# A change to a kernel

A Trainium2 kernel in raw Bass. Each change is traced through the code before it is run; then its result is given, and at the end why.

## The inputs

From the reference program:

~~~python
D_MODEL = 2048
BATCH = 1
SEQ = 256
DEPTH = 1
HEAD_DIM = 128
SB_HEADS = 8
DSA_HEADS = 8
IDX_HEADS = 16
IDX_DIM = 64
TOPK_MAX = 256
D_FF = 5632
CONV_WIDTH = 3
Q_BLOCK = 128
ROPE_THETA = 10000.0
NORM_EPS = 1e-6
N_MOD = 6
SB_WIDTH = SB_HEADS * HEAD_DIM
DSA_WIDTH = DSA_HEADS * HEAD_DIM
IDX_Q_WIDTH = IDX_HEADS * IDX_DIM
IN_SPLIT_SIZES = (SB_WIDTH, SB_WIDTH, SB_WIDTH, DSA_WIDTH, DSA_WIDTH, DSA_WIDTH,
                  IDX_Q_WIDTH, IDX_DIM, IDX_HEADS, D_MODEL, D_MODEL)
IN_WIDTH = 3 * SB_WIDTH + 3 * DSA_WIDTH + IDX_Q_WIDTH + IDX_DIM + IDX_HEADS + 2 * D_MODEL
N_META = 16
CONV_W = D_MODEL // 2
N_CONV_GROUPS = 16
CONV_K = 3
RWKV_W = D_MODEL // 2
HEAD_N = 64
N_RWKV_HEADS = RWKV_W // HEAD_N
DECAY_LORA = 96
AAA_LORA = 96
GATE_LORA = 256
FFN_K = 3
RMS_EPS = 1e-6
GN_EPS = 64e-5
DECAY_SCALE = math.exp(-0.5)
CONV_COLS = 3 * CONV_W
RWKV_COLS = 3 * RWKV_W + DECAY_LORA + AAA_LORA + GATE_LORA
IN_COLS = CONV_COLS + RWKV_COLS
def setup_inputs(seed=0):
    out = dict(first_inputs(seed))
    for name, value in second_inputs(seed + 1).items():
        if name != "x":
            out[name + "_2"] = value
    return out
def setup_inputs(seed=0):
    import zlib
    import numpy as np
    out = dict(_drawn_inputs(seed))
    spreads = {}
    factors = {'conv_b': 4.674,
     'w_decay_up_2': 8.0,
     'a_up_2': 3.4,
     'k_k_2': 8.0,
     'ln_x_w_2': 2.995,
     'ln_x_b_2': 7.735}
    for name, (base, spread) in spreads.items():
        noise = np.random.default_rng([zlib.crc32(name.encode()), seed]).standard_normal(out[name].shape)
        drawn = base * np.exp(spread * noise) if base else spread * noise
        out[name] = jnp.asarray(drawn.astype(out[name].dtype))
    for name, factor in factors.items():
        out[name] = (out[name] * factor).astype(out[name].dtype)
    return out
~~~

## The kernel

This version passes the check below. Parts that the changes do not touch are left out, as marked.

~~~python
import math
from contextlib import ExitStack
import numpy as np
import concourse.bass as bass
from concourse import mybir
F32 = mybir.dt.float32
F32R = mybir.dt.float32r
I32 = mybir.dt.int32
ACT = mybir.ActivationFunctionType
ALU = mybir.AluOpType
AX = mybir.AxisListType.X
P = 128
D = 2048
WORK = 18432
KD = D // P
T = 256
META = 16
NT = META + T
F = 5632
KF = F // P
HD = 128
IDX_HEADS = 16
IDX_D = 64
# ... lines 24 to 34 left out
HALO = 2
UP_END = KF * T + 8 * NT + 4 * T + 8 * T
MIX_AT = META - HALO
CONV_AT = MIX_AT - HALO
NMIX = NT - MIX_AT
# ... lines 40 to 46 left out
BIG = 1e30
C = 64
NG = 5
# ... lines 50 to 54 left out
KW = W // P
LORA = 96
# ... lines 57 to 63 left out
LORA_OFF = RW_OFF + 3 * W
GD_OFF = LORA_OFF + 2 * LORA
# ... lines 66 to 92 left out
    at, where = 0, {}
# ... lines 94 to 98 left out
    count, before = [0] * NSLOT, {}
    for name, iters, units, slots, dmas in STREAM:
        before[name] = list(count)
# ... lines 102 to 105 left out
    count, before = 0, {}
    for name, iters, units, _, _ in STREAM:
        before[name] = count
# ... lines 109 to 116 left out
        self.eng, self.sem, self.base, self.i, self.per, self.n = eng, sem, 0, 0, 0, 0
# ... lines 118 to 152 left out
def build(nc, A, out):
    before, unit0 = landed_before(), units_before()
    with ExitStack() as ctx:
# ... lines 156 to 162 left out
        def sem(name):
            return ctx.enter_context(nc.semaphore(name))
        bank = ctx.enter_context(nc.psum_tensor("bank", [P, 8, 512], F32))
# ... lines 166 to 183 left out
        ones = sb("ones", [P, P])
# ... lines 185 to 195 left out
        epsc = sb("epsc", [P, 2])
# ... lines 197 to 201 left out
        gf_squared = sb("gf_squared", [P, KD])
# ... lines 203 to 216 left out
        def const(name):
            lo, hi = cw[name]
            return consts[:, lo:hi]
# ... lines 220 to 269 left out
        merge_read = [sem(f"merge_read{s}") for s in range(3)]
        rest_copied, joined = sem("rest_copied"), sem("joined")
# ... lines 272 to 279 stand in the diff
            sem(n) for n in ("kk_squared", "kk_summed", "kk_floored", "kk_rooted", "kk_inverse", "kk_spread", "kk_scaled"))
        cum_done, exps_done, feat_done, zeroed, nb_done, nb_ready, kb_done, kb_ready, nt_done, tt_set, g_set = (
            sem(n) for n in ("cum_done", "exps_done", "feat_done", "zeroed", "nb_done", "nb_ready", "kb_done", "kb_ready",
# ... lines 283 to 290 stand in the diff
            sem(n) for n in ("mean_raw", "centred", "y_squared", "y_normed", "gate_copied", "gate_tiles"))
        loraup_tiles, loraup_evac = sem("loraup_tiles"), sem("loraup_evac")
# ... lines 293 to 408 left out
        yconv, zr, lw, aa, kk, gd, mids, ecm, decay, reset, wdad, bs, cs, chs = carve(
# ... lines 410 to 417 left out
        R_AT, K_AT, V_AT, A_AT = KW, 2 * KW, 3 * KW, 6 * KW
        B_AT = 5 * KW
        NL0, NL1, KL0, KL1, XA, tB, tK, tV, G0, G1, TT0, TT1 = carve(
            (8, P), (8, P), (8, P), (8, P), (8, P), (512,), (512,), (512,), (8, C), (8, C), (8, C), (8, C), of=mats)
        NLs, KLs, Gs, TTs = (NL0, NL1), (KL0, KL1), (G0, G1), (TT0, TT1)
        W1, NM0, NM1, UM, QT, R2, yM, H1, Ep, rkr, Hg = carve(
# ... lines 424 to 429 left out
        def NL(g):
            return NLs[g % 2] if g else NL_meta
# ... lines 432 to 437 left out
        mixT, tok_squares = tiles[:, 2 * KW:4 * KW, :], tiles[:, 4 * KW:6 * KW, :]
        first_inverse = tiles[:, 4 * KW, 0:T]
        spare_const = consts[:, cw["past"][0]:cw["seen"][1]]
        per_token, per_token2 = spare_const[:, 0:NT], spare_const[:, NT:2 * NT]
        zt = bs
        halves_of_p = [slice(0, C), slice(C, P)]
        def combos(g):
            if g == 0:
                return [(i, i, None, e, e, 0) for i in range(KW) for e in range(2)]
            return [(4 * p + 2 * b + e, 2 * (g - 1) + p, 2 * b + s, e, s, META + P * b + C * s)
                    for p in range(2) for b in range(2) for s in range(2) for e in range(2)]
# ... lines 449 to 458 left out
        def hop_at(g, n):
            return 1 + (NG - 2) * (g - 1) + n
# ... lines 461 to 467 stand in the diff
            return x.rearrange("p a (b s t) -> p a b s t", b=2, s=2)[:, :, :, s, :]
        def of_head(m, h):
            return m.rearrange("p (q h) t -> p q h t", h=2)[:, :, h, :]
        def pick_heads(j):
            return const("pick")[:, 14 - 2 * j:14 - 2 * j + RH]
# ... lines 473 to 610 left out
        def load_root_table():
            n = norms["act"]
            nc.scalar.activation(root_table[:, n:n + 1], epsc[:, 0:1], ACT.Sqrt)
# ... lines 614 to 655 left out
        def _(pe):
# ... lines 657 to 890 left out
            def pair_of_tiles(phase, s, i, rhs, width, free, wide=False, between=None):
                for quarter in range(4):
                    quarter_of_pair(phase, s, 2 * s + quarter // 2, quarter, i, rhs, width, free, wide)
                    if between:
                        between(quarter)
            def token_sums(n):
# ... lines 897 to 907 stand in the diff
                def body(i):
                    def bank_free(q):
# ... lines 910 to 914 left out
                    if first(i):
                        for u in range(4):
# ... lines 917 to 922 stand in the diff
                        pair_of_tiles(phase, s, i, *src(s)[0:2], bank_free, wide=src(s)[2],
                                      between=turn_res if phase == "up2" and first(i) and s == 2 else None)
                        if phase == "up2" and first(i) and s == 2:
                            pe.wait_ge(turned_back, 8)
# ... lines 927 to 933 stand in the diff
                    for n in range(4):
                        t, f = quarter // 2, 4 * (quarter % 2 * 2 + b) + n
                        last = nc.tensor.transpose(bank[:, 6 + b, n * P:(n + 1) * P], x1[:, f, t * P:(t + 1) * P], const("ident"))
# ... lines 937 to 1032 left out
            rows = halves_of_p
            def mm(out_ap, a, b, start=True, stop=True):
                return nc.tensor.matmul(out_ap, a, b, start=start, stop=stop, skip_group_check=True)
# ... lines 1036 to 1055 left out
            def gram_nt(g, b0):
                for j, i, c, e, s, a in combos(g):
                    last = mm(bank[rows[s], b0 + j % 2, j // 2 * C:(j // 2 + 1) * C], stationary(A_AT, raM[:, :, 1, :], i, e, a, g),
                              stationary(B_AT, bM, i, e, a, g))
                    if g and e:
                        last = mm(bank[rows[crossed(g, e, s)], b0 + 1, (4 + j // 2) * C:(5 + j // 2) * C], stationary(B_AT, bM, i, e, a, g),
                                  stationary(A_AT, raM[:, :, 1, :], i, e, a, g))
                last.then_inc(nt_done, 1)
            def shared(r, b0, at, g, j, e):
                if g == 0:
                    return bank[rows[r], b0, head_cols(j)]
                return bank[rows[r], b0 + e, (at + j // 2) * C:(at + j // 2 + 1) * C]
            def to_tokens(g, b, src, pad, at=0, across=False):
                for j, i, c, e, s, a in combos(g):
                    last = mm(shared(crossed(g, e, s) if across else s, b, at, g, j, e), stationary(src, pad, i, e, a, g),
                              const("halves")[rows[e], :])
                last.then_inc(tok_done, 1)
# ... lines 1073 to 1078 stand in the diff
            def um(g):
                pe.wait_ge(xl_ready, g + 1)
                pe.wait_ge(g_ready, level_at(g, levels(g) - 1) + 1)
                if g:
                    pe.wait_ge(y_read, g)
                for j, i, c, e, s, a in combos(g):
                    at = rows[crossed(g, e, s)]
                    G = GG(g)[at, j, :]
# ... lines 1087 to 1093 stand in the diff
            def qt(g):
                pe.wait_ge(um_ready, 2 * g + 2)
                for j, i, c, e, s, a in combos(g):
                    last = mm(bank[rows[e], 6 + s, head_cols(j // 2)], UM[rows[s], j, C:P], tB[rows[s], head_cols(j)])
                last.then_inc(q_done, 1)
            def r2(g):
# ... lines 1100 to 1136 stand in the diff
                if n == 0:
                    pe.wait_ge(s_sum, g + 1)
                    pe.wait_ge(q_ready, g)
                    pe.wait_ge(h_ready, 1)
                else:
# ... lines 1142 to 1148 stand in the diff
                pe.wait_ge(h_ready, hop_at(g, NG - 2))
# ... lines 1150 to 1162 stand in the diff
                if l == 0:
                    pe.wait_ge(tt_set, g + 1)
                else:
                    pe.wait_ge(tt_ready, turn_at(g, l - 1) + 1)
# ... lines 1167 to 1173 stand in the diff
                    pe.wait_ge(g_set, g + 1)
                else:
                    pe.wait_ge(g_ready, n)
                if l < levels(g) - 1:
                    for j, i, c, e, s, a in combos(g):
# ... lines 1179 to 1184 stand in the diff
                last.then_inc(g_done, 1)
            def tokens_bk(g):
                if g < NG - 1:
                    pe.wait_ge(tt_set, g + 2)
                to_tokens(g, 3, B_AT, bM)
                to_tokens(g, 3, K_AT, kM, at=4)
            def tokens_va(g):
                pe.wait_ge(tok_ready, 4 * g + 2)
                to_tokens(g, 3, V_AT, vM)
                to_tokens(g, 3, A_AT, raM[:, :, 1, :], at=4, across=True)
# ... lines 1195 to 1206 left out
            pe.wait_ge(kb_ready, 1)
# ... lines 1208 to 1215 left out
            pe.wait_ge(tok_ready, 1)
            to_tokens(0, 5, A_AT, raM[:, :, 1, :])
            deepen(0, 1)
            pe.wait_ge(feat_done, 2)
            gram_nb(1)
            widen(0, 2)
            pe.wait_ge(nb_ready, 2)
# ... lines 1223 to 1280 stand in the diff
                    if j >= 3:
                        pe.wait_ge(centred, j - 2)
                    products(bank[:, j % 3, 0:NMIX], [(gup[:, k, j * P:(j + 1) * P], gd[:, k, MIX_AT:NT]) for k in range(2)])\
                        .then_inc(gate_tiles, 1)
            def means(js, at=0):
                for j in js:
                    pe.wait_ge(gate_copied, j + 1)
# ... lines 1288 to 1294 stand in the diff
            qt(h)
            r2(h)
            pe.wait_ge(y_read, NG - 1)
            means(range(3))
            sums(h)
# ... lines 1300 to 1355 left out
        def _(act):
# ... lines 1357 to 1367 left out
            def modulation(k):
                act.wait_ge(ada_used, 2 * k + 2)
                nc.scalar.activation(mod[:, 0, k:k + 1], mod[:, 0, k:k + 1], ACT.Identity, bias=param("b_ada", k))
                step(nc.scalar.activation(gain[:, 0, k:k + 1], mod[:, 1, k:k + 1], ACT.Identity, scale=param("g_mix", k),
                                          bias=mod[:, 2, k:k + 1]))
# ... lines 1373 to 1589 left out
            def up(s, i):
# ... lines 1591 to 1593 left out
                for t in range(2):
                    q = 2 * s + t
                    nc.scalar.activation(cv[:, q, 0:T], bank[:, q, T:2 * T], ACT.Copy).then_inc(rest_copied, 1)
                for t in range(2):
# ... lines 1598 to 1600 left out
                    nc.scalar.activation(cv[:, q, 0:T], us[:, q, :], ACT.Identity, scale=pcol("conv_w", 4 * KF + f),
                                         bias=pcol("conv_b", f)).then_inc(tap_done, 1)
# ... lines 1603 to 1610 left out
            nc.scalar.activation(hhi[:, :, 0:META], hT[:, :, 0:META], ACT.Copy).then_inc(h_meta, 1)
            by_rows_act("down", lambda u, i: [tile(actT, i * 4 + u)], (acted, KF))
            phase_end(act, 10, meet=False)
            def hand_raw(ready, src, dst, g, then=None):
                for f in range(KD):
                    act.wait_ge(tile_done, ready + f + 1)
                    nc.scalar.activation(dst(hhi, f), src(f), ACT.Copy, scale=g[:, f:f + 1]).then_inc(h_hi, 1)
                    nc.scalar.activation(dst(tok_squares, f), src(f), ACT.Square).then_inc(tok_squared, 1)
# ... lines 1619 to 1631 stand in the diff
                return x[:, f, MIX_AT:NT]
            nc.scalar.activation(tok_squares[:, :, 0:META], res[:, :, 0:META], ACT.Square)
# ... lines 1634 to 1637 left out
            def rkv(s, i):
                for t in range(2):
# ... lines 1640 to 1642 left out
                    act.wait_ge(z_ready, f + 1)
                    nc.scalar.activation(tile(zr, f), zt[:, t, :], ACT.Copy, scale=m).then_inc(own_done, 1)
# ... lines 1645 to 1649 left out
            def lora(s, i):
                for t, (dst, src, m) in enumerate(lora_parts[2 * s:2 * s + 2]):
                    act.wait_ge(z_ready, 3 * KW + 2 * s + t + 1)
                    nc.scalar.activation(dst, src, ACT.Copy, scale=m).then_inc(own_done, 1)
            linear_act("lora", lora)
            phase_end(act, 14, meet=False)
            def beside_conv2(k):
# ... lines 1657 to 1665 left out
                if 7 <= k < 7 + 2 * KW:
# ... lines 1667 to 1669 left out
                    nc.scalar.activation((lw, aa)[u][:, j, :], bank[:, 6 + (n + 1) % 2, 0:NT], ACT.Sigmoid,
                                         bias=param(("w0", "a0")[u], j)).then_inc(loraup_evac, 1)
# ... lines 1672 to 1686 left out
            def exps(g):
                if g > 1:
                    act.wait_ge(feat_done, g)
                two = slice(2 * (g - 1), 2 * g)
                nc.scalar.activation(Ep, cums[:, two, META:NT], ACT.Exp)
                nc.scalar.activation(cums[:, two, META:NT], cums[:, two, META:NT], ACT.Exp, scale=-1.0)
                nc.scalar.activation(lw[:, two, META:NT], lw[:, two, META:NT], ACT.Exp).then_inc(exps_done, 1)
            def copy_w1(g, l):
                n = level_at(g, l)
                act.wait_ge(w1_done, n + 1)
                if g == 0:
                    nc.scalar.activation(W1.rearrange("p a t -> p (a t)"), bank[:, 0, :], ACT.Copy).then_inc(w1_ready, 1)
                else:
                    nc.scalar.activation(by_head(W1), in_banks(0, 0), ACT.Copy).then_inc(w1_ready, 1)
            def copy_tokens(g, k):
                act.wait_ge(tok_done, 4 * g + (k // 2 * 2 + 2 if g else k + 1))
                to = XA[:, :, C:P] if k == 3 else (tB, tK, tV)[k].rearrange("p (j t) -> p j t", j=8)
                if g == 0:
                    ins = nc.scalar.activation(to, bank[:, (5, 6, 7, 5)[k], :].rearrange("p (j t) -> p j t", j=8), ACT.Copy)
                else:
                    ins = nc.scalar.activation(by_head(to), in_banks(3, k % 2 * 4), ACT.Copy)
                ins.then_inc(tok_ready, 1)
            def copy_xl(g):
                act.wait_ge(xl_done, g + 1)
                if g == 0:
                    nc.scalar.activation(XA[:, :, 0:C], bank[:, 3, :].rearrange("p (j t) -> p j t", j=8), ACT.Copy).then_inc(xl_ready, 1)
                else:
                    nc.scalar.activation(by_head(XA[:, :, 0:C]), in_banks(3, 0), ACT.Copy).then_inc(xl_ready, 1)
            def copy_um(g):
                if g == 0:
                    act.wait_ge(um_done, 2)
                    nc.scalar.activation(UM[:, :, 0:C], bank[:, 4, :].rearrange("p (j t) -> p j t", j=8), ACT.Copy).then_inc(um_ready, 2)
                    return
# ... lines 1720 to 1726 stand in the diff
                if g == 0:
                    nc.scalar.activation(yM[:, :, 0:META], bank[:, 6, :].rearrange("p (j t) -> p j t", j=8)[:, :, 0:META], ACT.Copy)\
                        .then_inc(y_read, 1)
                    return
                for s in range(2):
                    ins = nc.scalar.activation(by_slot(tiles[:, pairs_of(R_AT, g), META:NT], s),
                                               bank[:, 6 + s, 0:T].rearrange("p (a b t) -> p a b t", a=2, b=2), ACT.Copy)
                ins.then_inc(y_read, 1)
            all_read(act, "conv2")
            copy_w1(0, 0)
            exps(1)
            copy_tokens(0, 0)
            copy_tokens(0, 1)
            copy_w1(0, 1)
# ... lines 1741 to 1767 stand in the diff
                    nc.scalar.activation(y_gate[:, j, :], bank[:, j % 3, 0:NMIX], ACT.Copy).then_inc(gate_copied, 1)
            def square_y(js):
                for j in js:
                    act.wait_ge(centred, j + 1)
                    nc.scalar.activation(kk[:, j, MIX_AT:NT], y_tail[:, j, :], ACT.Square).then_inc(y_squared, 1)
            copy_xl(NG - 1)
# ... lines 1774 to 1784 left out
            nc.scalar.activation(y_heads, bank[0:RH, 2, 0:NMIX], ACT.Sqrt, scale=1.0 / RN, bias=epsc[0:RH, 1:2]).then_inc(kk_rooted, 1)
# ... lines 1786 to 1818 left out
            def up2(s, i):
                if s == 0 and not first(i):
                    act.wait_ge(evac["up2"], i * 8)
                if s % 2 == 0:
                    for t in range(2):
                        act.wait_ge(gate_scaled, i * 4 + (s + t + 1))
                        nc.scalar.activation(cv[:, 2 * s + t, 0:T], cv[:, 2 * s + t + 2, HALO:T + HALO], ACT.Copy,
                                             scale=pcol("conv_ffn", 4 * i + (s + t + 2 * KF))).then_inc(tap_done, 1)
# ... lines 1827 to 1849 left out
        def _(dve):
# ... lines 1851 to 2310 left out
            handed["dve"] += 1
            phase_end(dve, 10, meet=False)
# ... lines 2313 to 2319 stand in the diff
                    mine, second = per_token[:, META:NT], per_token2[:, 0:T]
# ... lines 2321 to 2327 stand in the diff
                step.settle()
            def scale_tokens(dst, src, f, waits=True):
                if waits:
                    dve.wait_ge(evac["rkv"], f - 1)
                nc.vector.tensor_tensor(dst, src, per_token[0:dst.shape[0], :], ALU.mult).then_inc(z_ready, 1)
# ... lines 2333 to 2427 left out
            def conv_taps(i):
# ... lines 2429 to 2439 left out
                for t in range(2):
                    f = i * 2 + t
                    dve.wait_ge(b_copied, i * 2 + (t + 1))
                    nc.vector.tensor_tensor(yconv[:, f, MIX_AT:NT], yconv[:, f, MIX_AT:NT], bs[:, t, HALO:NCONV], ALU.mult).then_inc(evac["conv2"], 1)
            def features_meta():
# ... lines 2445 to 2450 left out
                nc.vector.tensor_tensor(kM[:, :, m], zr[:, KW:2 * KW, m], cums[:, :, m], ALU.mult).then_inc(feat_done, 1)
            for k in range(48):
# ... lines 2453 to 2458 left out
                if quarter == 3 and s < 2:
# ... lines 2460 to 2462 left out
                    elif i:
                        dve.wait_ge(x_read, 2 * i)
                    for t in range(2):
                        nc.vector.tensor_tensor((bs, cs)[s][:, t, 0:NCONV], bank[:, 2 * s + t, 0:NCONV],
                                                (per_token, per_token2)[s][:, CONV_AT:NT], ALU.mult)\
                            .then_inc((b_copied, c_copied)[s], 1)
# ... lines 2469 to 2479 stand in the diff
                nc.vector.tensor_tensor(zr[:, two, m], Ep, zr[:, two, m], ALU.mult)
            def features_rest(g):
                m, two = slice(META, NT), slice(2 * (g - 1), 2 * g)
                nc.vector.tensor_tensor(decay[:, two, 1:NG - 1], Ep[:, :, C - 1:T - 1:C], ecm[:, two, 2:NG], ALU.mult)
                nc.vector.tensor_tensor(tiles[:, pairs_of(K_AT, g), m], tiles[:, pairs_of(K_AT, g), m], cums[:, two, m], ALU.mult)
                nc.vector.tensor_tensor(aa[:, two, m], aa[:, two, m], cums[:, two, m], ALU.mult).then_inc(feat_done, 1)
            def masked(dst, b0, name, width):
                for h in range(2):
                    b = bank[:, b0 + h, 0:4 * width].rearrange("p (q t) -> p q t", q=4)
                    ins = nc.vector.scalar_tensor_tensor(of_head(dst, h), b, BIG, over(const(name), 4), ALU.min, ALU.mult)
                return ins
            def take_nb(g, b0=3):
                dve.wait_ge(nb_done, g + 1)
                masked(NL(g), b0, "causal", P).then_inc(nb_ready, 1)
            def take_kb(g, b0=3):
                dve.wait_ge(kb_done, g + 1)
                masked(KLs[g % 2], b0, "causal", P).then_inc(kb_ready, 1)
            def take_nt(g, b0):
                dve.wait_ge(nt_done, g + 1)
                ins = masked(TT(g), b0, "first_turned", C)
                if g:
                    ins = nc.vector.scalar_tensor_tensor(of_head(GG(g), 1), bank[:, b0 + 1, 4 * C:8 * C].rearrange("p (q t) -> p q t", q=4), BIG,
                                                         over(const("first"), 4), ALU.min, ALU.mult)
                step(ins)
                nc.vector.tensor_tensor(TT(g), TT(g), over(const("halves"), 8), ALU.add).then_inc(tt_set, 1)
            def begin_g(g):
                dve.wait_ge(nb_ready, g + 1)
                if g:
                    step(nc.vector.tensor_tensor(of_head(GG(g), 0), of_head(NL(g), 0)[:, :, C:P], over(const("first"), 4), ALU.mult))
                else:
                    step(nc.vector.tensor_tensor(GG(g), NL(g)[:, :, C:P], over(const("first"), 8), ALU.mult))
                nc.vector.tensor_tensor(GG(g), GG(g), over(const("halves"), 8), ALU.add).then_inc(g_set, 1)
            def add_turned(g, l):
                dve.wait_ge(tt_done, turn_at(g, l) + 1)
                if g == 0:
                    t, u = TT(g).rearrange("p a t -> p (a t)"), bank[:, 1, :]
                else:
                    t, u = by_head(TT(g)), in_banks(0, 4)
                nc.vector.tensor_tensor(t, t, u, ALU.add).then_inc(tt_ready, 1)
            def add_g(g, l):
# ... lines 2520 to 2522 left out
                nc.vector.tensor_tensor(t, t, bank[:, 2, :], ALU.add).then_inc(g_ready, 1)
            def take_qt(g):
                dve.wait_ge(q_done, g)
                for s in range(2):
                    ins = nc.vector.tensor_tensor(QT[:, s, :, :], bank[:, 6 + s, 0:T].rearrange("p (q t) -> p q t", q=4),
                                                  over(const("halves"), 4), ALU.add)
                ins.then_inc(q_ready, 1)
            def take_r2(g):
                dve.wait_ge(r2_done, g)
                for s in range(2):
                    ins = nc.vector.tensor_tensor(R2[:, s, :, :].rearrange("p (a b) t -> p a b t", a=2),
                                                  bank[:, 3 + s, 0:T].rearrange("p (a b t) -> p a b t", a=2, b=2),
                                                  by_slot(tiles[:, pairs_of(R_AT, g), META:NT], s), ALU.add)
                ins.then_inc(r2_ready, 1)
            def take_first():
                dve.wait_ge(s_sum, 1)
                nc.vector.tensor_tensor(H1, bank[:, 5, :].rearrange("p (i v) -> p i v", i=KW),
# ... lines 2540 to 2553 stand in the diff
            begin_g(0)
            phase_end(dve, 15, meet=False)
# ... lines 2556 to 2561 stand in the diff
            features_rest(1)
            conv_taps(3)
            add_turned(0, 1)
            add_g(0, 1)
            take_nb(1)
            take_kb(1)
# ... lines 2568 to 2611 stand in the diff
                    nc.vector.scalar_tensor_tensor(y_tail[:, j, :], bank[:, at + j % 3, 0:NMIX], -1.0 / RN, y_tail[:, j, :],
                                                   ALU.mult, ALU.add).then_inc(centred, 1)
            def gate_y(js):
                for n in range(js.start, js.stop + 1):
                    if n < js.stop:
                        dve.wait_ge(kk_scaled, KW + n + 1)
                        step.wait()
                        ins = nc.vector.scalar_tensor_tensor(y_tail[:, n, :], y_tail[:, n, :], param("ln_b", n), lw[:, n, MIX_AT:NT],
# ... lines 2620 to 2679 left out
            def add_mixed(at):
                if at < KD:
                    ins = nc.vector.scalar_tensor_tensor(mixT[:, at, MIX_AT:NT], mixT[:, at, MIX_AT:NT], param("g_post_mix", at), rms[:, 0:NMIX],
# ... lines 2683 to 2823 left out
        at = np.arange(P) % d
# ... lines 2825 to 2881 left out
~~~

## The check

Each version is built for the chip and then run in the instruction-level simulator with its race detector on. The run must end, and the outputs must be finite and agree with the reference within bounds. A version can fail by a data race, a semaphore race, a deadlock, NaN or inf, wrong values, a read of memory that it has not written, or a refusal by the build. The simulator fills memory that was never written with NaN and refuses most reads of bytes that still belong to an earlier tile.

## Change 1, to the kernel above

~~~diff
--- before.py
+++ after.py
@@ -272,8 +272,8 @@
         merged, tap_done, silu_done, acted = sem("merged"), sem("tap_done"), sem("silu_done"), sem("acted")
         c_landed, c_ready = sem("c_landed"), sem("c_ready")
         b_copied, x_read = sem("b_copied"), sem("x_read")
-        tok_squared, tok_summed, tok_rooted, tok_scaled, z_ready, gate_scaled = (
-            sem(n) for n in ("tok_squared", "tok_summed", "tok_rooted", "tok_scaled", "z_ready", "gate_scaled"))
+        tok_squared, tok_summed, tok_taken, tok_scaled, z_ready, gate_scaled = (
+            sem(n) for n in ("tok_squared", "tok_summed", "tok_taken", "tok_scaled", "z_ready", "gate_scaled"))
         c_copied, own_done, lora_ready = (sem(n) for n in ("c_copied", "own_done", "lora_ready"))
         res_turned, turned_back, f_done, f_squared = (sem(n) for n in ("res_turned", "turned_back", "f_done", "f_squared"))
         kk_squared, kk_summed, kk_floored, kk_rooted, kk_inverse, kk_spread, kk_scaled = (
@@ -283,8 +283,8 @@
                              "nt_done", "tt_set", "g_set"))
         nm_ready, w1_done, w1_ready, tt_done, tt_ready, g_done, g_ready, tok_done, tok_ready = (
             sem(n) for n in ("nm_ready", "w1_done", "w1_ready", "tt_done", "tt_ready", "g_done", "g_ready", "tok_done", "tok_ready"))
-        xl_done, xl_ready, um_done, um_ready, q_done, q_ready, r2_done, r2_ready, s_half, s_sum, hop_done, h_ready, y_done, y_read = (
-            sem(n) for n in ("xl_done", "xl_ready", "um_done", "um_ready", "q_done", "q_ready", "r2_done", "r2_ready", "s_half",
+        xl_done, xl_ready, um_done, um_ready, q_done, q_ready, r2_done, r2_ready, s_sum, hop_done, h_ready, y_done, y_read = (
+            sem(n) for n in ("xl_done", "xl_ready", "um_done", "um_ready", "q_done", "q_ready", "r2_done", "r2_ready",
                              "s_sum", "hop_done", "h_ready", "y_done", "y_read"))
         bonus_done, bonus_ready = sem("bonus_done"), sem("bonus_ready")
         mean_raw, centred, y_squared, y_normed, gate_copied, gate_tiles = (
@@ -461,7 +461,7 @@
         def levels(g):
             return META_LEVELS if g == 0 else len(LEVELS)
         def bonus_bank(g, p):
-            return 5 + 2 * p if g == 1 else 3 + p
+            return 5 + 2 * p if g == 1 else 5
         def pairs_of(at, g):
             return slice(at + 2 * (g - 1), at + 2 * g)
         def by_slot(x, s):
@@ -897,11 +897,22 @@
                 pe.wait_ge(tok_squared, KD * n)
                 cols = slice(0 if n == 1 else MIX_AT, NT)
                 for k in range(KD):
-                    last = nc.tensor.matmul(bank[:, 6, cols], ones[:], tok_squares[:, k, cols], start=k == 0, stop=k == KD - 1)
+                    part = slice(k % 4 * 32, k % 4 * 32 + 32)
+                    last = nc.tensor.matmul(bank[part, 6, cols], ones[:, 0:32], tok_squares[:, k, cols], start=k < 4, stop=k >= KD - 4,
+                                            skip_group_check=True)
+                last.then_inc(tok_summed, 1)
                 if n == 1:
                     for k in range(KD):
-                        last = nc.tensor.matmul(bank[:, 7, 0:T], gf_squared[:, k:k + 1].to_broadcast([P, P]), tok_squares[:, k, META:NT],
-                                                start=k == 0, stop=k == KD - 1)
+                        part = slice(k % 4 * 32, k % 4 * 32 + 32)
+                        last = nc.tensor.matmul(bank[part, 7, 0:T], gf_squared[:, k:k + 1].to_broadcast([P, 32]), tok_squares[:, k, META:NT],
+                                                start=k < 4, stop=k >= KD - 4, skip_group_check=True)
+                    last.then_inc(tok_summed, 1)
+            def token_totals(n):
+                cols = slice(0 if n == 1 else MIX_AT, NT)
+                pe.wait_ge(tok_taken, 2 if n == 1 else 5)
+                last = nc.tensor.matmul(bank[:, 6, cols], ones[:], per_token[:, cols], start=True, stop=True)
+                if n == 1:
+                    last = nc.tensor.matmul(bank[:, 7, 0:T], ones[:], per_token2[:, 0:T], start=True, stop=True)
                 last.then_inc(tok_summed, 1)
             def linear(phase, src, free=None, sums=None):
                 _, count, per, _, _ = PLAN[phase]
@@ -917,6 +928,8 @@
                             s, half = pair_of(phase, u, i)
                             for quarter in (2 * half, 2 * half + 1):
                                 quarter_of_pair(phase, s, u, quarter, i, *src(s)[0:2], bank_free, src(s)[2])
+                                if u == 3 and quarter % 2 == 0 and sums:
+                                    token_totals(sums)
                             if u == 2 and sums:
                                 token_sums(sums)
                     for s in range(2 if first(i) else 0, per // 2):
@@ -927,7 +940,7 @@
                 repeat(pe, count, body)
             def turn_res(quarter):
                 if quarter == 0:
-                    pe.wait_ge(tok_rooted, 3)
+                    pe.wait_ge(tok_taken, 6)
                 else:
                     pe.wait_ge(turned_back, 2 * quarter)
                 for b in range(2):
@@ -1073,6 +1086,9 @@
             def head_cols(j):
                 return slice(j * C, (j + 1) * C)
             def xl(g):
+                pe.wait_ge(tok_ready, 4 * g + 4)
+                if g == 0:
+                    pe.wait_ge(bonus_ready, 2)
                 for j, i, c, e, s, a in combos(g):
                     last = mm(shared(crossed(g, e, s), 3, 0, g, j, e), KLs[g % 2][rows[s], j, C:P], tV[rows[s], head_cols(j)])
                 last.then_inc(xl_done, 1)
@@ -1087,7 +1103,7 @@
                     if g == 0:
                         last = mm(bank[rows[s], 4, head_cols(j)], G, XA[at, j, 0:C])
                     else:
-                        last = mm(bank[rows[s], (4, 6)[j // 4] + e, j // 2 % 2 * P:(j // 2 % 2 + 1) * P], G, XA[at, j, :])
+                        last = mm(bank[rows[s], (3, 6)[j // 4] + e, j // 2 % 2 * P:(j // 2 % 2 + 1) * P], G, XA[at, j, :])
                     if g and j == 3 and e == 1 and s == 1:
                         last.then_inc(um_done, 1)
                 last.then_inc(um_done, 2 if g == 0 else 1)
@@ -1100,37 +1116,29 @@
                 for j, i, c, e, s, a in combos(g):
                     last = mm(bank[rows[e], 3 + s, head_cols(j // 2)], UM[rows[s], j, C:P], NL(g)[rows[s], j, 0:C])
                 last.then_inc(r2_done, 1)
-            def outer(g, j, i, c, e, s, start):
-                p = i if g == 0 else 2 * c + j // 4
-                o = bank[rows[e], 5, head_cols(p)]
-                mm(o, tK[rows[s], head_cols(j)], tV[rows[s], head_cols(j)], start=start, stop=False)
-                return mm(o, tB[rows[s], head_cols(j)], UM[rows[s], j, 0:C], start=False)
-            def own(g, j, e, s, start):
-                o = bank[rows[e], 6 + (s if g else 0), head_cols(j // 2 if g else j)]
-                mm(o, tV[rows[s], head_cols(j)], KLs[g % 2][rows[s], j, 0:C], start=start, stop=False)
-                return mm(o, UM[rows[s], j, 0:C], NL(g)[rows[s], j, 0:C], start=False)
+            def own(g, j, e, s):
+                return bank[rows[e], 6 + (s if g else 0), head_cols(j // 2 if g else j)]
+            def outer(g, j, i, c, e):
+                return bank[rows[e], 5, head_cols(i)] if g == 0 else bank[rows[e], 6 + c % 2, head_cols(4 + c // 2 * 2 + j // 4)]
             def sums(g):
                 pe.wait_ge(um_ready, 2 * g + 2)
-                if g == 0:
-                    for j, i, c, e, s, a in combos(g):
-                        last = outer(g, j, i, c, e, s, j == 0)
-                    last.then_inc(s_sum, 1)
-                    for j, i, c, e, s, a in combos(g):
-                        last = own(g, j, e, s, j == 0)
-                    last.then_inc(y_done, 1)
-                    return
-                pe.wait_ge(q_ready, g)
-                for half in range(2):
-                    if half:
-                        pe.wait_ge(s_half, g)
-                    at = [x for x in combos(g) if x[4] == half and x[2] < NG - 2]
-                    rest = [x for x in combos(g) if x[4] != half]
-                    for n, (j, i, c, e, s, a) in enumerate(rest):
-                        own(g, j, e, s, n < 2)
-                        if n < len(at):
-                            j, i, c, e, s, a = at[n]
-                            last = outer(g, j, i, c, e, s, half == 0 and n < 2)
-                    last.then_inc(s_sum if half else s_half, 1)
+                if g:
+                    pe.wait_ge(q_ready, g)
+                for q in range(1 if g == 0 else 4):
+                    four = combos(g) if g == 0 else combos(g)[4 * q:4 * q + 4]
+                    kept = [x for x in four if g == 0 or x[2] < NG - 2]
+                    for j, i, c, e, s, a in four:
+                        mm(own(g, j, e, s), tV[rows[s], head_cols(j)], KLs[g % 2][rows[s], j, 0:C], start=j < 2 and (g > 0 or j == 0),
+                           stop=False)
+                    for j, i, c, e, s, a in four:
+                        last = mm(own(g, j, e, s), UM[rows[s], j, 0:C], NL(g)[rows[s], j, 0:C], start=False)
+                    if g == 0:
+                        last.then_inc(y_done, 1)
+                    for j, i, c, e, s, a in kept:
+                        mm(outer(g, j, i, c, e), tK[rows[s], head_cols(j)], tV[rows[s], head_cols(j)], start=g == 0 and j == 0, stop=False)
+                    for j, i, c, e, s, a in kept:
+                        last = mm(outer(g, j, i, c, e), tB[rows[s], head_cols(j)], UM[rows[s], j, 0:C], start=False)
+                last.then_inc(s_sum, 1)
             def state(g, c, i, e):
                 return H1[rows[e], i, :] if c == 0 else Hg[rows[e], c - 1, i % 2, :]
             def hop(g, n):
@@ -1142,7 +1150,7 @@
                     pe.wait_ge(h_ready, hop_at(g, n))
                 for j, i, c, e, s, a in combos(g):
                     if c == n:
-                        last = mm(bank[rows[e], 5, head_cols(2 * c + j // 4)], QT[rows[e], s, j // 2, :], state(g, c, i, e), start=False)
+                        last = mm(outer(g, j, i, c, e), QT[rows[e], s, j // 2, :], state(g, c, i, e), start=False)
                 last.then_inc(hop_done, 1)
             def carried(g):
                 pe.wait_ge(r2_ready, g)
@@ -1150,13 +1158,12 @@
                 for j, i, c, e, s, a in combos(g):
                     last = mm(bank[rows[e], 6 + s, head_cols(j // 2)], state(g, c, i, e), R2[rows[e], s, j // 2, :], start=False)
                 last.then_inc(y_done, 1)
-            def bonus(g):
-                if g > 1:
-                    pe.wait_ge(tt_set, g + 1)
-                    pe.wait_ge(tok_ready, 4 * g)
-                for p in range(2):
-                    last = nc.tensor.matmul(bank[:, bonus_bank(g, p), 0:NT], const("heads"), rkr[:, p, :], start=True, stop=True)
-                last.then_inc(bonus_done, 1)
+            def bonus(g, p):
+                if g == 2 and p == 0:
+                    pe.wait_ge(h_ready, 1)
+                elif g > 1:
+                    pe.wait_ge(bonus_ready, 2 * (g - 1) + p)
+                nc.tensor.matmul(bank[:, bonus_bank(g, p), 0:NT], const("heads"), rkr[:, p, :], start=True, stop=True).then_inc(bonus_done, 1)
             def widen(g, l):
                 n = level_at(g, l)
                 pe.wait_ge(nm_ready, n + 1)
@@ -1167,7 +1174,7 @@
                 for j, i, c, e, s, a in combos(g):
                     last = mm(shared(crossed(g, e, s), 0, 0, g, j, e), NM(n)[rows[s], j, :], TT(g)[rows[s], j, :])
                 last.then_inc(w1_done, 1)
-            def deepen(g, l):
+            def deepen(g, l, between=None):
                 n = level_at(g, l)
                 pe.wait_ge(w1_ready, n + 1)
                 if l == 0:
@@ -1179,6 +1186,8 @@
                         at = rows[crossed(g, e, s)]
                         last = mm(shared(s, 1 if g == 0 else 0, 4, g, j, e), GG(g)[at, j, :], W1[at, j, :])
                     last.then_inc(tt_done, 1)
+                if between:
+                    between()
                 for j, i, c, e, s, a in combos(g):
                     at = rows[crossed(g, e, s)]
                     last = mm(bank[at, 2, head_cols(j)], W1[at, j, :], GG(g)[at, j, :])
@@ -1223,58 +1232,57 @@
             gram_kb(1)
             deepen(0, 2)
             pe.wait_ge(tok_ready, 4)
-            bonus(1)
+            bonus(1, 0)
+            bonus(1, 1)
             pe.wait_ge(kb_ready, 2)
             gram_nt(1, 3)
-            def after(g):
-                if g == NG - 1:
-                    pe.wait_ge(tok_ready, 4 * g + 4)
-                else:
-                    pe.wait_ge(bonus_ready, g + 1)
-                xl(g)
+            def next_turned(n):
+                pe.wait_ge(kb_ready, n + 1)
+                gram_nt(n, 3)
+                bonus(n, 1)
             for g in range(1, NG):
                 h, n = g - 1, g + 1
                 more = n < NG
                 widen(g, 0)
-                after(h)
+                if h:
+                    tokens_va(h)
+                if h > 1:
+                    carried(h - 1)
                 deepen(g, 0)
+                xl(h)
+                widen(g, 1)
                 um(h)
-                widen(g, 1)
+                deepen(g, 1)
                 if h:
                     qt(h)
-                deepen(g, 1)
+                widen(g, 2)
                 if h:
                     r2(h)
-                widen(g, 2)
                 sums(h)
-                deepen(g, 2)
                 if h:
                     pe.wait_ge(r2_ready, h)
                 if more:
                     pe.wait_ge(feat_done, n + 1)
                     gram_nb(n)
-                if h:
-                    hop(h, 0)
-                widen(g, 3)
+                deepen(g, 2)
                 if more:
                     pe.wait_ge(nb_ready, n + 1)
                     gram_kb(n)
-                deepen(g, 3)
+                widen(g, 3)
+                if h:
+                    hop(h, 0)
+                if more:
+                    bonus(n, 0)
+                    deepen(g, 3, between=lambda: next_turned(n))
+                else:
+                    deepen(g, 3)
                 if h:
                     hop(h, 1)
-                if more:
-                    pe.wait_ge(kb_ready, n + 1)
-                    gram_nt(n, 3)
                 widen(g, 4)
                 tokens_bk(g)
+                deepen(g, 4)
                 if h:
                     hop(h, 2)
-                deepen(g, 4)
-                tokens_va(g)
-                if h:
-                    carried(h)
-                if more:
-                    bonus(n)
             gup = ring[:, 3, 0:2 * W].rearrange("p (k n) -> p k n", k=2)
             def gates(js):
                 for j in js:
@@ -1288,7 +1296,9 @@
                     nc.tensor.matmul(bank[:, at + j % 3, 0:NMIX], const("heads"), y_tail[:, j, :], start=True, stop=True)\
                         .then_inc(mean_raw, 1)
             h = NG - 1
-            after(h)
+            tokens_va(h)
+            carried(h - 1)
+            xl(h)
             um(h)
             pe.wait_ge(lora_landed, 48)
             gates(range(3))
@@ -1619,13 +1629,19 @@
                     if f == 7 and then:
                         then()
             def token_roots(n):
-                act.wait_ge(tok_summed, n)
                 cols = slice(0 if n == 1 else MIX_AT, NT)
-                nc.scalar.activation(per_token[:, cols], bank[:, 6, cols], ACT.Sqrt, scale=1.0 / D, bias=epsc[:, 0:1]).then_inc(tok_rooted, 1)
+                load_root_table()
+                act.wait_ge(tok_summed, 1 if n == 1 else 4)
+                nc.scalar.activation(per_token[:, cols], bank[:, 6, cols], ACT.Copy).then_inc(tok_taken, 1)
+                if n == 1:
+                    act.wait_ge(tok_summed, 2)
+                    nc.scalar.activation(per_token2[:, 0:T], bank[:, 7, 0:T], ACT.Copy).then_inc(tok_taken, 1)
+                act.wait_ge(tok_summed, 3 if n == 1 else 5)
+                nc.scalar.activation(per_token[:, cols], bank[:, 6, cols], ACT.Sqrt, scale=1.0 / (32 * D), bias=epsc[:, 0:1]).then_inc(tok_taken, 1)
                 if n == 1:
                     act.wait_ge(tok_scaled, 1)
-                    nc.scalar.activation(per_token2[:, 0:T], per_token2[:, 0:T], ACT.Sqrt, scale=1.0 / D, bias=epsc[:, 0:1])\
-                        .then_inc(tok_rooted, 1)
+                    nc.scalar.activation(per_token2[:, 0:T], per_token2[:, 0:T], ACT.Sqrt, scale=1.0 / (32 * D), bias=epsc[:, 0:1])\
+                        .then_inc(tok_taken, 1)
             def behind_halo(x, f):
                 return x[:, f, META:NT]
             def with_halo(x, f):
@@ -1720,7 +1736,7 @@
                 for half in range(2):
                     act.wait_ge(um_done, 2 * g + half + 1)
                     nc.scalar.activation(by_head(UM[:, 4 * half:4 * half + 4, :]),
-                                         bank[:, 4 + 2 * half:6 + 2 * half, 0:T].rearrange("p h (q t) -> p h q t", q=2),
+                                         bank[:, 3 + 3 * half:5 + 3 * half, 0:T].rearrange("p h (q t) -> p h q t", q=2),
                                          ACT.Copy).then_inc(um_ready, 1)
             def copy_y(g):
                 act.wait_ge(y_done, g + 1)
@@ -1741,27 +1757,30 @@
             copy_tokens(0, 2)
             copy_tokens(0, 3)
             copy_w1(0, 2)
+            exps(2)
+            def behind_inverse(h):
+                copy_tokens(h, 2)
+                copy_tokens(h, 3)
+                copy_y(h - 1)
             for g in range(1, NG):
                 h, n = g - 1, g + 1
-                more = n < NG
                 copy_w1(g, 0)
+                if h:
+                    behind_inverse(h)
                 copy_xl(h)
-                if more:
-                    exps(n)
+                copy_w1(g, 1)
                 copy_um(h)
-                copy_w1(g, 1)
+                if n + 1 < NG:
+                    exps(n + 1)
                 copy_w1(g, 2)
-                if h == 0:
-                    copy_y(h)
                 copy_w1(g, 3)
                 copy_w1(g, 4)
-                if not more:
-                    act.wait_ge(bonus_ready, NG - 1)
+                if n == NG:
+                    act.wait_ge(bonus_ready, 2 * (NG - 1))
                     nc.scalar.activation(tiles[:, R_AT:R_AT + KW, 0:META], yM[:, :, 0:META], ACT.Copy)
-                for k in range(4):
-                    copy_tokens(g, k)
-                if h:
-                    copy_y(h)
+                copy_tokens(g, 0)
+                copy_tokens(g, 1)
+            behind_inverse(NG - 1)
             def copy_gates(js):
                 for j in js:
                     act.wait_ge(gate_tiles, j + 1)
@@ -2313,7 +2332,7 @@
             phase_end(dve, 11, meet=False)
             phase_end(dve, 12, meet=False)
             def token_inverses(n):
-                dve.wait_ge(tok_rooted, 1 if n == 1 else 3)
+                dve.wait_ge(tok_taken, 3 if n == 1 else 6)
                 cols = slice(0 if n == 1 else MIX_AT, NT)
                 step(nc.vector.reciprocal(per_token[:, cols], per_token[:, cols]))
                 if n == 1:
@@ -2321,7 +2340,7 @@
                     step(nc.vector.tensor_tensor(second, bank[:, 7, 0:T], mine, ALU.mult))
                     nc.vector.tensor_tensor(second, second, mine, ALU.mult).then_inc(tok_scaled, 1)
                     nc.vector.tensor_copy(first_inverse, mine)
-                    dve.wait_ge(tok_rooted, 2)
+                    dve.wait_ge(tok_taken, 4)
                     step(nc.vector.reciprocal(second, second))
                     step(nc.vector.tensor_tensor(mine, mine, second, ALU.mult))
                     step(nc.vector.tensor_tensor(per_token2, per_token, per_token, ALU.mult))
@@ -2469,11 +2488,12 @@
                 if quarter == 3 and s == 2 and i < 3:
                     conv_hidden(i)
                     conv_taps(i)
-            def features(g):
+            def features_bonus(g):
                 for p in range(2):
                     i = 2 * (g - 1) + p
                     ins = nc.vector.scalar_tensor_tensor(rkr[:, p, :], zr[:, i, :], param("r_k", i), zr[:, KW + i, :], ALU.mult, ALU.mult)
                 step(ins)
+            def features(g):
                 dve.wait_ge(exps_done, g + 1)
                 m, two = slice(META, NT), slice(2 * (g - 1), 2 * g)
                 nc.vector.scalar_tensor_tensor(kk[:, two, m], lw[:, two, m], -1.0, kk[:, two, m], ALU.mult, ALU.mult)
@@ -2540,14 +2560,12 @@
                                         decay[:, :, 0:1].to_broadcast([P, KW, C]), ALU.mult).then_inc(h_ready, 1)
             def take_hop(g, n):
                 dve.wait_ge(hop_done, (NG - 2) * (g - 1) + n + 1)
-                nc.vector.tensor_tensor(Hg[:, n, :, :], bank[:, 5, n * P:(n + 1) * P].rearrange("p (a v) -> p a v", a=2),
+                nc.vector.tensor_tensor(Hg[:, n, :, :], bank[:, 6 + n % 2, (2 + n // 2) * P:(3 + n // 2) * P].rearrange("p (a v) -> p a v", a=2),
                                         decay[:, 2 * (g - 1):2 * g, n + 1:n + 2].to_broadcast([P, 2, C]), ALU.mult).then_inc(h_ready, 1)
-            def take_bonus(g):
-                dve.wait_ge(bonus_done, g)
-                for p in range(2):
-                    i = 2 * (g - 1) + p
-                    ins = nc.vector.tensor_tensor(lw[:, i, :], zr[:, 2 * KW + i, :], bank[:, bonus_bank(g, p), 0:NT], ALU.mult)
-                ins.then_inc(bonus_ready, 1)
+            def take_bonus(g, p):
+                dve.wait_ge(bonus_done, 2 * (g - 1) + p + 1)
+                i = 2 * (g - 1) + p
+                nc.vector.tensor_tensor(lw[:, i, :], zr[:, 2 * KW + i, :], bank[:, bonus_bank(g, p), 0:NT], ALU.mult).then_inc(bonus_ready, 1)
             dve.wait_ge(lo_done, twice("conv2", 5, 3) + 2)
             take_nb(0, 6)
             take_nt(0, 0)
@@ -2556,6 +2574,7 @@
             all_read(dve, "conv2")
             take_kb(0, 2)
             conv_hidden(3)
+            features_bonus(1)
             features(1)
             add_turned(0, 0)
             add_g(0, 0)
@@ -2568,44 +2587,51 @@
             add_g(0, 2)
             take_nt(1, 3)
             begin_g(1)
-            take_bonus(1)
+            take_bonus(1, 0)
+            take_bonus(1, 1)
+            features_bonus(2)
+            features(2)
             for g in range(1, NG):
                 h, n = g - 1, g + 1
                 more = n < NG
                 add_turned(g, 0)
                 add_g(g, 0)
                 if more:
-                    features(n)
+                    features_rest(n)
+                add_turned(g, 1)
                 if h:
                     take_qt(h)
-                add_turned(g, 1)
                 add_g(g, 1)
                 if h:
                     take_r2(h)
                 if more:
-                    features_rest(n)
+                    take_nb(n)
                 add_turned(g, 2)
                 add_g(g, 2)
-                if h == 0:
+                if more:
+                    take_kb(n)
+                if h:
+                    take_hop(h, 0)
+                else:
                     take_first()
                 if more:
-                    take_nb(n)
-                if h:
-                    take_hop(h, 0)
+                    take_bonus(n, 0)
+                add_turned(g, 3)
                 if more:
-                    take_kb(n)
-                add_turned(g, 3)
+                    take_nt(n, 3)
                 add_g(g, 3)
+                if more:
+                    begin_g(n)
+                    take_bonus(n, 1)
                 if h:
                     take_hop(h, 1)
-                if more:
-                    take_nt(n, 3)
-                    begin_g(n)
+                if n + 1 < NG:
+                    features_bonus(n + 1)
                 if h:
                     take_hop(h, 2)
                 add_g(g, 4)
-                if more:
-                    take_bonus(n)
+                if n + 1 < NG:
+                    features(n + 1)
             def centre(js, at=0):
                 for j in js:
                     dve.wait_ge(mean_raw, j + 1)
~~~

### Trace

1. Hunks in order.
   - Semaphores: `tok_rooted` becomes `tok_taken`; `s_half` goes.
   - `bonus_bank`: bank 5 for every g>1.
   - `token_sums`: four 32-partition column groups of banks 6/7; new `token_totals`, called inside `linear`; `turn_res` waits 6.
   - `xl`: own waits. `um`: banks 3/4 and 6/7.
   - `sums`/`outer`/`hop`: hop sums move from bank 5 to columns 256:512 of banks 6/7.
   - `bonus(g, p)` split; `deepen` gains `between`; PE loop reordered.
   - ACT: `token_roots`, `copy_um` banks, new order with `behind_inverse`.
   - DVE: `token_inverses` counts, `features_bonus`, `take_hop`, `take_bonus(g, p)`, new order.

2. Token sums arithmetic. `part = k % 4 * 32`, `start=k < 4`: each quadrant gets one starting matmul (k=0..3) and three additions. Every partition of a quadrant then holds that quadrant's partial sum. `ones` times `per_token` adds 128 partitions, giving 32 times the total, which `1.0 / (32 * D)` undoes. Does the second quantity also divide once? `second` is bank 7 times `mine` twice, then Sqrt with the same scale: consistent. The four groups use all 128 rows and differ by column tile only. The PSUM page of the Trainium skill lets different column tiles share a bank and keeps the written bits per quadrant, so the starts do not disturb each other.

3. Token counters. `tok_summed`: 1, 2, 3 in n=1 and 4, 5 in n=2; ACT waits 1, 2, 3, then 4, 5. `tok_taken`: copies 1, 2, roots 3, 4; then 5, 6. PE waits 2 and 5, DVE 3, 4 and 6, `turn_res` 6. All agree. `per_token[:, cols]` and `per_token2[:, 0:T]` are written by ACT before PE reads exactly those columns. The roots overwrite them only after `tok_summed` 3 or 5, so PE's reads have ended. The place of the `token_roots` call and the size of `root_table` are in left-out lines.

4. Start of loop, g=1 (h=0). `xl(0)` writes bank 3, last holding `gram_nt(1, 3)`; `widen(1,0)` waits `tt_set` 2, which `take_nt` raises after `step(ins)` on its bank reads. `um(0)` writes bank 4, covered likewise. `sums(0)` uses banks 5 and 6: tokens there are covered by `tok_ready` 4 and bonus by `bonus_ready` 2 in `xl(0)`. Starts happen at j=0 for each e only, so later columns overwrite on clear bits, then add.

5. Bank 5 afterwards. `bonus(2,0)` waits `h_ready` 1, which `take_first` raises after reading bank 5. `bonus(2,1)` waits `bonus_ready` 2*(1)+1 = 3; `bonus(3,0)` waits 4; `bonus(4,1)` waits 7. Each waits for the read of its predecessor. `rkr` is single: `features_bonus(3)` follows `take_bonus(2,1)`, which waited `bonus_done` 4. Is `rkr` for n=2 ready before `bonus(2,0)`? PE has waited `feat_done` 3, raised by the later DVE `features_rest(2)`, after `step(ins)`. Ordered.

6. Middle trip g=2 (h=1): `tokens_va(1)` waits `tok_ready` 6 before reusing banks 3/4; `xl(1)` waits 8. `um(1)` waits `xl_ready` 2 and `y_read` 1, so bank 3/4 values and `copy_y(0)`'s bank 6 are read. `copy_um` reads `3 + 3 * half` to `5 + 3 * half`, i.e. 3:5 and 6:8, matching `(3, 6)[j // 4] + e`. `qt(1)` waits `um_ready` 4 and writes banks 6/7; `sums(1)` waits `q_ready` 1.

7. Removal of `s_half`: can two row tiles now write one bank together? In `own` the bank is 6+s with operands on `rows[s]`. In `outer`, c = 2b+s, so `6 + c % 2` is again 6+s, also on `rows[s]`. One row tile per bank; the wait is not needed. `hop` uses row tile e into rows[e], after `s_sum`: distinct quadrants.

8. Written bits in `sums(1)`. q=0 holds j=0,1 with all four (s,e), each starting once: both partition halves of banks 6 and 7 are cleared before any outer product. Columns 4+: c=0 bank 6 blocks 4,5; c=1 bank 7 blocks 4,5; c=2 bank 6 blocks 6,7. `take_hop` reads columns (2+n//2)*128 of bank 6+n%2: 256:384, 256:384, 384:512. Match. No other start touches banks 6/7 before `carried(1)`: tokens and grams use 3/4, bonus 5, inverse 0 to 2.

9. `carried(1)` now runs in g=3 ahead of `um(2)`. It waits `h_ready` `hop_at(1, 3)` = 4, so all hops are read. `Hg`, `R2` and `QT` are rewritten only after `hop(2,·)`, `r2(2)`, `qt(2)`, which PE issues later, and MATMULs complete in program order. `um(2)` waits `y_read` 2 from `copy_y(1)`, in `behind_inverse(2)` ahead of `copy_xl(2)`: no cycle.

10. Operand buffers. `KLs[g % 2]`: `take_kb(3)` rewrites KL1 after `gram_kb(3)`, behind `xl(1)` and `sums(1)`. `NL(3)`: behind `r2(1)` and `sums(1)`. `GG(3)`: behind `um(1)`. `tB`, `tK`: behind `sums(h)`; `tV` and `XA` wait `tok_done` of later PE work.

11. Deadlock walk at g=2. PE: deepen 1, qt, widen 2, r2, sums, gram_nb, deepen 2, gram_kb, widen 3, hop 0, bonus(3,0), deepen 3 with gram_nt and bonus(3,1), hop 1, widen 4, tokens_bk, deepen 4, hop 2. DVE: add_turned 1, take_qt, add_g 1, take_r2, take_nb, level 2, take_kb, take_hop 0, take_bonus 0, add_turned 3, take_nt, add_g 3, begin_g, take_bonus 1, hop 1, features_bonus(4), hop 2, add_g 4, features(4). `hop(1,2)` comes after deepen 4, and DVE awaits it before `add_g(2,4)`: no PE wait between needs that add. ACT `exps(4)` waits `feat_done` 4, raised by `features_rest(3)` after level 0. `features(4)` waits `exps_done` 5. It progresses.

12. Ends. At g=4 `tokens_bk` needs no `tt_set`: banks 3/4 were drained by `r2_ready` 3. ACT waits `bonus_ready` 8, eight being the total. After the loop `tokens_va(4)`, `carried(3)`, `xl(4)`, and `y_read` 4 from `copy_y(3)`. `exps(2)` before the loop waits `feat_done` 2, met by `features_rest(1)`. The final hops and later `means` calls are in left-out lines.

13. Weighing. No printed line leaves an access unordered or a count unmet. The riskiest new access is the outer sums sharing banks 6/7 with `own`; `6 + c % 2` (one row tile per bank) and the starts of q=0 close it. Remaining risk sits in unseen tails and in the position of `token_roots`. A pass is the forecast.

Verdict before the run: it passes the check (chance of passing: 83 in 100).

### Result

The version failed with a data race.

~~~text
PsumBankConflict: PSUM bank conflict (core 0): PE WRITE(bank) and the earlier DVE READ(bank) both use PSUM bank 2, partitions 0-31, and nothing orders them: the earlier instruction is DVE instruction #1990 and engine PE is only synchronized with DVE instructions through #1986.
Prior Instruction I-19109 : DVE TensorTensor wait:S[g_done]>=8 out=[dt.float32@mats_58_set+7168:[[8704, 128], [1, 512]]] in=[dt.float32@mats_58_set+7168:[[8704, 128], [1, 512]], dt.float32@bank_set+1024:[[4096, 128], [1, 512]]] op=AluOpType.add  update:S[g_ready]++1
Current Instruction I-9040 :  PE Matmult out=[dt.float32@bank_set+1024:[[4096, 64], [1, 64]]] in=[dt.float32@mats_58_set+6656:[[8704, 64], [1, 64]], dt.float32@spare_59_set:[[8192, 64], [1, 64]]] start_tensor_calc=True stop_tensor_calc=True tile_size=(64, 64) tile_position=(0, 0) 
~~~

## Trying a fix

The message names a PE matmul into bank 2, columns 0:64, that is not ordered behind a DVE add reading all 512 columns of bank 2. That add waits `g_done` 8, one count per level: three levels for g=0 and five for g=1, so it is `add_g(1, 4)`. The matmul is the first G product of `deepen(2, 0)`. At l=0 that waits only `g_set` 3, and `begin_g(2)` raises it before `add_g(1, 4)`. Formerly `after(1)` waited `bonus_ready` 2, raised behind that add; the change removed this wait and put `xl` and `um`, with its `g_ready` wait, behind `deepen(g, 0)`. A repair must make the first level wait for the previous group's last add. `deepen` is the place, since one line there covers g=2, 3 and 4; `g_ready` must reach `n`, as at other levels.

~~~diff
--- before.py
+++ after.py
@@ -1180,5 +1180,5 @@
                 if l == 0:
                     pe.wait_ge(g_set, g + 1)
-                else:
+                if n:
                     pe.wait_ge(g_ready, n)
                 if l < levels(g) - 1:
~~~

`deepen(2, 0)` now waits `g_ready` 8, which `add_g(1, 4)` raises after its bank 2 read; groups 3 and 4 wait 13 and 18 likewise. No cycle appears: before that add, DVE needs only `hop(h, 2)` and `deepen(g, 4)`, both issued earlier by PE. The next increment needs this `deepen` to finish, so the count is not raced. The risk left is a second fault in the reordered loop or in the left-out tail. Chance of passing: 83 in 100.

The patched version passed the check.

The run confirms that waiting for `g_ready` `n` closes the race and hangs nothing; the patched version was not run on a chip. It cures the fault and keeps the reorder. It gives up an overlap: the turned products in banks 0 and 1 now wait too. Moving `begin_g(n)` behind `add_g(g, 4)` would also order them, untried. "waits only `g_set` 3" omits `w1_ready`, and `um` stood behind `deepen(g, 0)` before the change.

## Why change 1 failed

A wait covers what its signalling engine had finished, or had itself waited for, before the increment, so `g_set` cannot cover a later add. Before the change `take_bonus(n)` followed that add, and its count carried the order. By the Trainium skill's PSUM page, a PE write meeting a DVE read in one bank and quadrant raises `PSUM_COLLISION` and can spoil the read; an early write also loses the product. A chip is exposed; whether timing hits is not run.

The trace in hindsight. No step followed bank 2 from one group to the next. Step 8 set it aside with "inverse 0 to 2", and step 6 opened trip g=2 with banks 3/4 without asking what releases bank 2 for `deepen(2, 0)`. Step 11 came closest: "DVE awaits it before `add_g(2,4)`: no PE wait between needs that add". It used the absence of a wait on that add as proof of progress and never asked whether the next trip's `deepen(g, 0)` needed one.

Step 13's "No printed line leaves an access unordered" is therefore false, and so is its placing of the remaining risk in unseen tails and `token_roots`: the fault lay in printed lines. The removed `after(g)` was not listed with its `bonus_ready` wait. For g=1 `g_set` suffices, because `begin_g(1)` follows `add_g(0, 2)`; so g=2 fails first. The patched version puts the missing wait into `deepen` itself, for every group after g=0.

To carry over. When a reorder removes or moves a wait, list every earlier read and write that it covered, on the signalling engine and on engines that this one had waited for, including accesses to banks unrelated to its name. For each PSUM bank reused across loop trips, find the wait, or the chain of waits, that puts the last read of one trip before the first write of the next.
